# A change to a kernel

A Trainium2 kernel in Tile. Each change is traced through the code before it is run; then its result is given, and at the end why.

## The inputs

From the reference program:

~~~python
D_MODEL = 1024
BATCH = 1
SEQ = 2048
DEPTH = 1
GDN_HEADS = 8
GDN_HEAD_DIM = 128
GDN_WIDTH = GDN_HEADS * GDN_HEAD_DIM
GDN_CONV = 4
CHUNK = 64
CONV_WIDTH = 1024
SHORT_CONV = 3
MIX_WIDTH = GDN_WIDTH + CONV_WIDTH
EPS = 1e-6
PROJ_SPLITS = (
    3 * GDN_WIDTH,
    GDN_WIDTH,
    GDN_HEADS,
    GDN_HEADS,
    CONV_WIDTH,
    CONV_WIDTH,
    CONV_WIDTH,
    CONV_WIDTH,
)
PROJ_WIDTH = sum(PROJ_SPLITS)
kernel_name = "hybrid_gdn_shortconv_block"
_drawn_inputs = setup_inputs
def setup_inputs(seed: int = 0) -> dict:
    key = jax.random.key(seed)
    ks = jax.random.split(key, 12)
    f32 = jnp.float32
    x = jax.random.normal(ks[0], (BATCH, SEQ, D_MODEL), f32)
    norm_in_w = 1.0 + 0.02 * jax.random.normal(ks[1], (DEPTH, D_MODEL), f32)
    w_in = jax.random.normal(ks[2], (DEPTH, D_MODEL, PROJ_WIDTH), f32) * D_MODEL ** -0.5
    conv_qkv_w = jax.random.normal(ks[3], (DEPTH, GDN_CONV, 3 * GDN_WIDTH), f32) * GDN_CONV ** -0.5
    A_log = jnp.log(jax.random.uniform(ks[4], (DEPTH, GDN_HEADS), f32, minval=1.0, maxval=16.0))
    dt = jnp.exp(jax.random.uniform(ks[5], (DEPTH, GDN_HEADS), f32,
                                    minval=math.log(1e-3), maxval=math.log(1e-1)))
    dt_bias = dt + jnp.log(-jnp.expm1(-dt))
    gdn_norm_w = 1.0 + 0.02 * jax.random.normal(ks[6], (DEPTH, GDN_HEAD_DIM), f32)
    conv_w = jax.random.normal(ks[7], (DEPTH, SHORT_CONV, CONV_WIDTH), f32) * SHORT_CONV ** -0.5
    conv_b = 0.01 * jax.random.normal(ks[8], (DEPTH, CONV_WIDTH), f32)
    w_out = jax.random.normal(ks[9], (DEPTH, MIX_WIDTH, D_MODEL), f32) * MIX_WIDTH ** -0.5
    final_norm_w = 1.0 + 0.02 * jax.random.normal(ks[10], (D_MODEL,), f32)
    return {"x": x, "norm_in_w": norm_in_w, "w_in": w_in, "conv_qkv_w": conv_qkv_w,
            "A_log": A_log, "dt_bias": dt_bias, "gdn_norm_w": gdn_norm_w,
            "conv_w": conv_w, "conv_b": conv_b, "w_out": w_out,
            "final_norm_w": final_norm_w}
def setup_inputs(seed=0):
    import zlib
    import numpy as np
    out = dict(_drawn_inputs(seed))
    spreads = {}
    factors = {'norm_in_w': 2.811, 'gdn_norm_w': 7.763, 'conv_b': 8.0, 'final_norm_w': 2.923}
    for name, (base, spread) in spreads.items():
        noise = np.random.default_rng([zlib.crc32(name.encode()), seed]).standard_normal(out[name].shape)
        drawn = base * np.exp(spread * noise) if base else spread * noise
        out[name] = jnp.asarray(drawn.astype(out[name].dtype))
    for name, factor in factors.items():
        out[name] = (out[name] * factor).astype(out[name].dtype)
    return out
~~~

## The kernel

This version passes the check below. Lines that stand in the diff are not repeated here, as marked.

~~~python
import math
from contextlib import ExitStack
import concourse.bass as bass
import concourse.tile as tile
from concourse import mybir
from concourse.masks import make_identity
from concourse._compat import with_exitstack
F32 = mybir.dt.float32
F32R = mybir.dt.float32r
AF = mybir.ActivationFunctionType
ALU = mybir.AluOpType
P = 128
EPS = 1e-6
PSUM = bass.MemoryType.PSUM
DRAM = bass.MemoryType.DRAM
@with_exitstack
def hybrid_layer_kernel(ctx, tc, x, norm_in_w, w_in, conv_qkv_w, A_log, dt_bias, gdn_norm_w,
                        conv_w, conv_b, w_out, final_norm_w, out):
    nc = tc.nc
    PE, ACT, DVE, POOL, SP = nc.tensor, nc.scalar, nc.vector, nc.gpsimd, nc.sync
    T, D = x.shape[-2], x.shape[-1]
    H = A_log.shape[-1]
    G = conv_b.shape[-1] // P
    KD = D // P
    HALF = T // 2
    BLK = min(512, HALF)
    NB = HALF // BLK
    NC = HALF // P
    CB = BLK // P
    KM = H + G
    NW = min(512, D)
    NN = D // NW
    R = H * NC
    xf = x[0]
    w_in, w_out = w_in[0], w_out[0]
    outf = out[0]
    w_in_v = w_in.rearrange("(k p) n -> p k n", p=P)
    w_out_v = w_out.rearrange("(k p) n -> p k n", p=P)
    colq, colk, colv, colz = 0, H * P, 2 * H * P, 3 * H * P
    colba = 4 * H * P
    colb = colba + 2 * H
    colc = colb + G * P
    colh = colc + G * P
    colzc = colh + G * P
    const = ctx.enter_context(tc.tile_pool(name="const", bufs=1))
    dram = ctx.enter_context(tc.tile_pool(name="dram", bufs=1, space=DRAM))
    psd = ctx.enter_context(tc.tile_pool(name="psd", bufs=3, space=PSUM))
    pst = ctx.enter_context(tc.tile_pool(name="pst", bufs=2, space=PSUM))
    psr = ctx.enter_context(tc.tile_pool(name="psr", bufs=2, space=PSUM))
    pso = ctx.enter_context(tc.tile_pool(name="pso", bufs=1, space=PSUM))
    def ps_dense():
        return psd.tile([P, 512], F32, tag="d", name="ps_d")
    def ps_t():
        return pst.tile([P, 512], F32, tag="t", name="ps_t")
    def ps_r():
        return psr.tile([P, 512], F32, tag="r", name="ps_r")
    mixd = dram.tile([T // P, P, KM, P], F32, name="mixd")
    ident = const.tile([P, P], F32, name="ident")
    make_identity(nc, ident)
    ones = const.tile([P, P], F32, name="ones")
    POOL.memset(ones, 1.0)
    incl = const.tile([P, P], F32, name="incl")
    POOL.affine_select(out=incl, in_=ones, pattern=[[1, P]], compare_op=ALU.is_ge, fill=0.0,
                       base=0, channel_multiplier=-1)
    after = const.tile([P, P], F32, name="after")
    POOL.affine_select(out=after, in_=ones, pattern=[[-1, P]], compare_op=ALU.is_ge, fill=0.0,
                       base=-1, channel_multiplier=1)
    mid = const.tile([P, P], F32, name="mid")
    POOL.affine_select(out=mid, in_=ones, pattern=[[0, P]], compare_op=ALU.is_ge, fill=0.0,
                       base=P // 2 - 1, channel_multiplier=-1)
    cent = const.tile([P, P], F32, name="cent")
    DVE.tensor_tensor(cent, incl, mid, op=ALU.subtract)
    ncent = const.tile([P, P], F32, name="ncent")
    DVE.tensor_tensor(ncent, mid, incl, op=ALU.subtract)
    half_pow = const.tile([P, max(NC, 8)], F32, name="half_pow")
    POOL.memset(half_pow, 0.5)
    nhalf_pow = const.tile([P, max(NC, 8)], F32, name="nhalf_pow")
    POOL.memset(nhalf_pow, -0.5)
    n1, n2, n3 = 4 * 3 * H, 3 * G, G
    rows_a = const.tile([P, P], F32, name="rows_a")
    rows_b = const.tile([P, P], F32, name="rows_b")
    POOL.memset(rows_a, 0.0)
    POOL.memset(rows_b, 0.0)
    SP.dma_start(rows_b[0:KD, :], norm_in_w[0].rearrange("(t c) -> t c", c=P))
    SP.dma_start(rows_b[KD:KD + 1, :], gdn_norm_w)
    SP.dma_start(rows_a[0:n1, :], conv_qkv_w[0].rearrange("j (t c) -> (j t) c", c=P))
    SP.dma_start(rows_a[n1:n1 + n2, :], conv_w[0].rearrange("j (t c) -> (j t) c", c=P))
    SP.dma_start(rows_a[n1 + n2:n1 + n2 + n3, :], conv_b[0].rearrange("(t c) -> t c", c=P))
    cols_a = const.tile([P, P], F32, name="cols_a")
    cols_b = const.tile([P, 16], F32, name="cols_b")
    pw = ps_t()
    PE.transpose(pw[:, 0:P], rows_a, ident)
    PE.transpose(pw[:, P:2 * P], rows_b, ident)
    DVE.tensor_copy(cols_a, pw[:, 0:P])
    DVE.tensor_copy(cols_b, pw[:, P:P + 16])
    def wq(j, t):
        i = j * 3 * H + t
        return cols_a[:, i:i + 1]
    def wc(j, t):
        i = n1 + j * G + t
        return cols_a[:, i:i + 1]
    def bc(t):
        i = n1 + n2 + t
        return cols_a[:, i:i + 1]
    gnw = cols_b[:, KD:KD + 1]
    nexpA = const.tile([P, H], F32, name="nexpA")
    dtb = const.tile([P, H], F32, name="dtb")
    SP.dma_start(nexpA, A_log.to_broadcast([P, H]))
    SP.dma_start(dtb, dt_bias.to_broadcast([P, H]))
    ACT.activation(nexpA, nexpA, AF.Exp)
    DVE.tensor_scalar(nexpA, nexpA, -1.0, None, op0=ALU.mult)
    S_all = const.tile([P, H, P], F32, name="S_all")
    Wt = [const.tile([P, NC, P], F32, name=f"Wt{i}") for i in range(2)]
    for w in Wt:
        POOL.memset(w, 0.0)
    Vt = const.tile([P, NC, 64], F32, name="Vt")
    POOL.memset(Vt, 0.0)
    halo = const.tile([P, 3 * H, 3], F32, name="halo")
    POOL.memset(halo, 0.0)
    halo_c = const.tile([P, G, 2], F32, name="halo_c")
    POOL.memset(halo_c, 0.0)
    with ExitStack() as main:
# ... lines 123 to 214 stand in the diff
            DVE.tensor_tensor(s, e, ab, op=ALU.mult)
            z = small("z2")
# ... lines 217 to 293 stand in the diff
            for b in range(NB):
                sl = slice(b * CB, (b + 1) * CB)
                pk = ps_t()
                for i in range(CB):
                    PE.transpose(pk[:, i * P:(i + 1) * P], kq[:, b * CB + i, 0, :], ident)
                for i in range(CB):
# ... lines 300 to 313 stand in the diff
                    c = c0 + i
                    PE.matmul(pq[:, i * 256:(i + 1) * 256], kq[:, c, 0, :],
                              kq[:, c].rearrange("p a i -> p (a i)"), start=True, stop=True)
                for i in range(2):
                    c = c0 + i
                    DVE.scalar_tensor_tensor(
# ... lines 320 to 325 stand in the diff
                SP.dma_start(nd[a].rearrange("c r x -> r c x"), NA[r0:r0 + 32, :, 0, r0:r0 + 32])
# ... lines 327 to 346 stand in the diff
                for i in range(CB):
                    c = b * CB + i
# ... lines 349 to 354 stand in the diff
                for i in range(CB):
# ... lines 356 to 377 stand in the diff
                              W[p1:p1 + 32, c, p1:p1 + 32], start=True, stop=True)
                    if a == 0:
                        PE.matmul(pq[p1:p1 + 32, c * 32:(c + 1) * 32], W[p1:p1 + 32, c, p1:p1 + 32],
                                  Q[p1:p1 + 32, c, 0:32], start=True, stop=True)
                DVE.tensor_copy(W[p0:p0 + 32, :, p1:p1 + 32],
                                pq[p0:p0 + 32, 0:N1].rearrange("p (c i) -> p c i", i=32))
# ... lines 384 to 406 stand in the diff
                    c = b * CB + i
                    first = half == 0 and c == 0
                    r = sm.tile([P, P], F32, tag="r", name="r")
                    if first:
                        DVE.tensor_scalar(r, vp[:, c, :], -1.0, None, op0=ALU.mult)
                    else:
                        pa = ps_r()
# ... lines 414 to 493 stand in the diff
        fnw = wo.tile([P, D], F32, name="fnw")
        SP.dma_start(fnw, final_norm_w.rearrange("(a d) -> a d", a=1).to_broadcast([P, D]))
        wh, wl = [], []
        for k in range(KM):
            raw = mp.tile([P, D], F32, tag="wor", name="wor")
            SP.dma_start(raw, w_out_v[:, k, :])
            a = wo.tile([P, D], F32R, name=f"woh{k}")
            b = wo.tile([P, D], F32R, name=f"wol{k}")
            ACT.activation(a, raw, AF.Copy)
            DVE.tensor_tensor(b, raw, a, op=ALU.subtract)
            wh.append(a)
            wl.append(b)
        for t in range(T // P):
            mr = mp.tile([P, KM, P], F32, tag="mr", name="mr", bufs=1)
            SP.dma_start(mr, mixd[t])
            mh = mp.tile([P, KM, P], F32R, tag="mh", name="mh")
            ml = mp.tile([P, KM, P], F32R, tag="ml", name="ml")
            ACT.activation(mh, mr, AF.Copy)
            DVE.tensor_tensor(ml, mr, mh, op=ALU.subtract)
            xx = mp.tile([P, D], F32, tag="xo", name="xo")
            SP.dma_start(xx, xf[t * P:(t + 1) * P, :])
            for n in range(NN):
                ns = slice(n * NW, (n + 1) * NW)
                ps = ps_dense()[:, 0:NW]
                for k in range(KM):
                    PE.matmul(ps, mh[:, k, :], wh[k][:, ns], start=k == 0, stop=False)
                    PE.matmul(ps, mh[:, k, :], wl[k][:, ns], start=False, stop=False)
                    PE.matmul(ps, ml[:, k, :], wh[k][:, ns], start=False, stop=k == KM - 1)
                DVE.tensor_tensor(xx[:, ns], ps, xx[:, ns], op=ALU.add)
            ss = mp.tile([P, 1], F32, tag="fs", name="fs")
            junk = mp.tile([P, D], F32, tag="wor", name="junkf")
            ACT.activation(junk, xx, AF.Square, accum_out=ss)
            DVE.tensor_scalar(ss, ss, 1.0 / D, EPS, op0=ALU.mult, op1=ALU.add)
            rs = mp.tile([P, 1], F32, tag="fr", name="fr")
            POOL.tensor_tensor(rs, ss, nhalf_pow[:, 0:1], op=ALU.pow)
            DVE.scalar_tensor_tensor(xx, xx, rs, fnw, op0=ALU.mult, op1=ALU.mult)
            SP.dma_start(outf[t * P:(t + 1) * P, :], xx)
_INS = ["x", "norm_in_w", "w_in", "conv_qkv_w", "A_log", "dt_bias", "gdn_norm_w", "conv_w", "conv_b",
        "w_out", "final_norm_w"]
def kernel(**inputs):
    import numpy as _np
    import concourse.bacc as _bacc
    import concourse.tile as _tile
    from concourse import mybir as _mybir
    from concourse.bass_utils import run_bass_kernel_spmd as _run
    nc = _bacc.Bacc("TRN2", target_bir_lowering=False, num_devices=1)
    arrays, args = {}, []
    for name in _INS:
        a = _np.ascontiguousarray(inputs[name])
        arrays[f"in_{name}_dram"] = a
        args.append(nc.dram_tensor(f"in_{name}_dram", a.shape, _mybir.dt.from_np(a.dtype),
                                   kind="ExternalInput").ap())
    shape = inputs["x"].shape
    args.append(nc.dram_tensor("out_0_dram", shape, _mybir.dt.from_np(_np.dtype("float32")),
                               kind="ExternalOutput").ap())
    with _tile.TileContext(nc) as tc:
        hybrid_layer_kernel(tc, *args)
    r = _run(nc, [arrays], core_ids=[0])
    return r.results[0]["out_0_dram"]
~~~

## The check

Each version is built for the chip and then run in the instruction-level simulator with its race detector on. The run must end, and the outputs must be finite and agree with the reference within bounds. A version can fail by a data race, a semaphore race, a deadlock, NaN or inf, wrong values, a read of memory that it has not written, or a refusal by the build. The simulator fills memory that was never written with NaN and refuses most reads of bytes that still belong to an earlier tile. Tile gives a tile its slot at its first write; tiles of one tag take their slots in the order in which the code first writes them, while other ready work may be reordered; a deadlock over slots is found when the kernel is built.

## Change 1, to the kernel above

~~~diff
--- before.py
+++ after.py
@@ -123,92 +123,144 @@
         hp = main.enter_context(tc.tile_pool(name="hp", bufs=1))
         wst = main.enter_context(tc.tile_pool(name="wst", bufs=2))
         sm = main.enter_context(tc.tile_pool(name="sm", bufs=2))
-        tp = main.enter_context(tc.tile_pool(name="tp", bufs=5))
+        tp = main.enter_context(tc.tile_pool(name="tp", bufs=6))
         hd = main.enter_context(tc.tile_pool(name="hd", bufs=1))
+        tasks = []
+        clock = [0]
+        done = set()
+        def spawn(gen, wait=0):
+            tasks.append([clock[0] + wait, gen])
+        def slot():
+            clock[0] += 1
+            for t in list(tasks):
+                if t[0] <= clock[0]:
+                    try:
+                        t[0] = clock[0] + next(t[1])
+                    except StopIteration:
+                        tasks.remove(t)
+        def need(*keys):
+            while not all(k in done for k in keys):
+                yield 1
         def t4(name):
             return tp.tile([P, HALF + 3], F32, tag="t4", name=name)
-        def prep_h(half):
-            xh, xl = {}, {}
-            for b in range(NB):
-                xt = []
+        def norm_x(half, b, out):
+            for i in range(CB):
+                t0 = half * HALF + b * BLK + i * P
+                xx = t4("xx")[:, 0:D]
+                SP.dma_start(xx, xf[t0:t0 + P, :])
+                out.append(xx)
+            yield 2
+            for xx in out:
+                ss = sm.tile([P, 1], F32, tag="ss", name="ss", bufs=4)
+                junk = psd.tile([P, 512], F32, tag="d", name="junk")
+                s2 = sm.tile([P, 2], F32, tag="s2", name="s2", bufs=4)
+                nj = (D + 511) // 512
+                for j in range(nj):
+                    w = min(512, D - j * 512)
+                    ACT.activation(junk[:, 0:w], xx[:, j * 512:j * 512 + w], AF.Square,
+                                   accum_out=s2[:, j:j + 1])
+                if nj == 2:
+                    DVE.tensor_tensor(ss, s2[:, 0:1], s2[:, 1:2], op=ALU.add)
+                    DVE.tensor_scalar(ss, ss, 1.0 / D, EPS, op0=ALU.mult, op1=ALU.add)
+                else:
+                    DVE.tensor_scalar(ss, s2[:, 0:1], 1.0 / D, EPS, op0=ALU.mult, op1=ALU.add)
+                rs = sm.tile([P, 1], F32, tag="rs", name="rs", bufs=4)
+                POOL.tensor_tensor(rs, ss, nhalf_pow[:, 0:1], op=ALU.pow)
+                yield 1
+                DVE.tensor_scalar(xx, xx, rs, None, op0=ALU.mult)
+        def trans_x(b, xt, xs):
+            xh, xl = xs
+            for k in range(KD):
+                pt = ps_t()
                 for i in range(CB):
-                    t0 = half * HALF + b * BLK + i * P
-                    xx = t4("xx")[:, 0:D] if D <= HALF + 3 else tp.tile([P, D], F32, tag="xbig", name="xx")
-                    SP.dma_start(xx, xf[t0:t0 + P, :])
-                    ss = sm.tile([P, 1], F32, tag="ss", name="ss", bufs=4)
-                    junk = wst.tile([P, D], F32, tag="junk", name="junk", bufs=1)
-                    ACT.activation(junk, xx, AF.Square, accum_out=ss)
-                    DVE.tensor_scalar(ss, ss, 1.0 / D, EPS, op0=ALU.mult, op1=ALU.add)
-                    rs = sm.tile([P, 1], F32, tag="rs", name="rs", bufs=4)
-                    POOL.tensor_tensor(rs, ss, nhalf_pow[:, 0:1], op=ALU.pow)
-                    DVE.tensor_scalar(xx, xx, rs, None, op0=ALU.mult)
-                    xt.append(xx)
-                for k in range(KD):
-                    pt = ps_t()
-                    for i in range(CB):
-                        PE.transpose(pt[:, i * P:(i + 1) * P], xt[i][:, k * P:(k + 1) * P], ident)
-                    hh = hp.tile([P, BLK], F32R, tag=f"xh{k}_{b}", name="hh")
-                    hl = hp.tile([P, BLK], F32R, tag=f"xl{k}_{b}", name="hl")
-                    ACT.activation(hh, pt[:, 0:BLK], AF.Copy, scale=cols_b[:, k:k + 1])
-                    DVE.scalar_tensor_tensor(hl, pt[:, 0:BLK], cols_b[:, k:k + 1], hh,
-                                             op0=ALU.mult, op1=ALU.subtract)
-                    xh[k, b], xl[k, b] = hh, hl
-            return xh, xl
-        def load_w(col):
-            raw = wst.tile([P, KD, P], F32, tag="wr", name="raw")
-            SP.dma_start(raw, w_in_v[:, :, col:col + P])
-            wh = wst.tile([P, KD, P], F32R, tag="wh", name="wh")
-            wl = wst.tile([P, KD, P], F32R, tag="wl", name="wl")
-            ACT.activation(wh, raw, AF.Copy)
-            DVE.tensor_tensor(wl, raw, wh, op=ALU.subtract)
-            return wh, wl
+                    PE.transpose(pt[:, i * P:(i + 1) * P], xt[i][:, k * P:(k + 1) * P], ident)
+                hh = hp.tile([P, BLK], F32R, tag=f"xh{k}_{b}", name="hh")
+                hl = hp.tile([P, BLK], F32R, tag=f"xl{k}_{b}", name="hl")
+                ACT.activation(hh, pt[:, 0:BLK], AF.Copy, scale=cols_b[:, k:k + 1])
+                DVE.scalar_tensor_tensor(hl, pt[:, 0:BLK], cols_b[:, k:k + 1], hh,
+                                         op0=ALU.mult, op1=ALU.subtract)
+                xh[k, b], xl[k, b] = hh, hl
+        def run(gen):
+            for _ in gen:
+                pass
+        raws, splits = {}, {}
+        def fetch(i):
+            if i < len(cols):
+                col, ba = cols[i]
+                raw = wst.tile([P, KD, P], F32, tag="wr", name="raw")
+                if ba:
+                    SP.dma_start(raw[:, :, 0:2 * H], w_in_v[:, :, colba:colba + 2 * H])
+                    POOL.memset(raw[:, :, 2 * H:P], 0.0)
+                else:
+                    SP.dma_start(raw, w_in_v[:, :, col:col + P])
+                raws[i] = raw
+        def split(i):
+            if i < len(cols):
+                raw, ba = raws.pop(i), cols[i][1]
+                wh = wst.tile([P, KD, P], F32R, tag="wh", name="wh")
+                ACT.activation(wh, raw, AF.Copy)
+                yield 1
+                if ba:
+                    DVE.tensor_tensor(wh[:, :, 2 * H:4 * H], raw[:, :, 0:2 * H], wh[:, :, 0:2 * H],
+                                      op=ALU.subtract)
+                    wl = None
+                else:
+                    wl = wst.tile([P, KD, P], F32R, tag="wl", name="wl")
+                    DVE.tensor_tensor(wl, raw, wh, op=ALU.subtract)
+                splits[i] = (wh, wl)
+        cur = [0]
+        def next_w():
+            i = cur[0]
+            cur[0] += 1
+            while i not in splits:
+                slot()
+            w = splits.pop(i)
+            fetch(i + 2)
+            spawn(split(i + 1), 1)
+            return w
         def dense(w, b, xs):
             xh, xl = xs
             wh, wl = w
             ps = ps_dense()
+            mm = []
             for k in range(KD):
-                PE.matmul(ps[:, 0:BLK], wh[:, k, :], xh[k, b], start=k == 0, stop=False)
-                PE.matmul(ps[:, 0:BLK], wh[:, k, :], xl[k, b], start=False, stop=False)
-                PE.matmul(ps[:, 0:BLK], wl[:, k, :], xh[k, b], start=False, stop=k == KD - 1)
+                mm += [(wh, k, xh), (wh, k, xl)] + ([(wl, k, xh)] if wl is not None else [])
+            for n, (w_, k, x_) in enumerate(mm):
+                PE.matmul(ps[:, 0:BLK], w_[:, k, :], x_[k, b], start=n == 0, stop=n == len(mm) - 1)
+                if n % 8 == 7 and n + 1 < len(mm):
+                    slot()
             return ps[:, 0:BLK]
         def gates(half, xs):
-            xh, xl = xs
-            raw = wst.tile([P, KD, P], F32, tag="wr", name="raw")
-            SP.dma_start(raw[:, :, 0:2 * H], w_in_v[:, :, colba:colba + 2 * H])
-            POOL.memset(raw[:, :, 2 * H:P], 0.0)
-            wab = wst.tile([P, KD, P], F32R, tag="wh", name="wab")
-            ACT.activation(wab, raw, AF.Copy)
-            DVE.tensor_tensor(wab[:, :, 2 * H:4 * H], raw[:, :, 0:2 * H], wab[:, :, 0:2 * H],
-                              op=ALU.subtract)
+            w = next_w()
             rows = t4("rows")
             for b in range(NB):
-                ps = ps_dense()
-                for k in range(KD):
-                    PE.matmul(ps[:, 0:BLK], wab[:, k, :], xh[k, b], start=k == 0, stop=False)
-                    PE.matmul(ps[:, 0:BLK], wab[:, k, :], xl[k, b], start=False, stop=k == KD - 1)
-                ACT.activation(rows[0:4 * H, b * BLK:(b + 1) * BLK], ps[0:4 * H, 0:BLK], AF.Copy)
+                ps = dense(w, b, xs)
+                ACT.activation(rows[0:4 * H, b * BLK:(b + 1) * BLK], ps[0:4 * H, :], AF.Copy)
+                slot()
+            spawn(gates_post(half, rows), 1)
+        def gates_post(half, rows):
             pt = ps_t()
             for c in range(NC):
                 PE.transpose(pt[:, c * 4 * H:(c + 1) * 4 * H], rows[0:4 * H, c * P:(c + 1) * P],
                              ident[0:4 * H, 0:4 * H])
             ptv = pt[:, 0:NC * 4 * H].rearrange("p (c j) -> p c j", j=4 * H)
-            lo = sm.tile([P, NC, 2 * H], F32, tag="lo", name="lo")
+            lo = sm.tile([P, NC, 2 * H], F32, tag="lo", name="lo", bufs=1)
             DVE.tensor_copy(lo, ptv[:, :, 2 * H:4 * H])
-            def small(name):
-                return sm.tile([P, H, NC], F32, tag=name, name=name)
-            tmp = sm.tile([P, 2 * H, NC], F32, tag="batmp", name="batmp")
+            def small(name, bufs=1):
+                return sm.tile([P, H, NC], F32, tag=name, name=name, bufs=bufs)
+            tmp = sm.tile([P, 2 * H, NC], F32, tag="batmp", name="batmp", bufs=1)
             DVE.tensor_tensor(tmp.rearrange("p h c -> p c h"), ptv[:, :, 0:2 * H], lo, op=ALU.add)
-            beta = small("beta")
-            ACT.activation(beta, tmp[:, 0:H, :], AF.Exp, scale=-1.0)
-            DVE.tensor_scalar(beta, beta, 1.0, None, op0=ALU.add)
-            DVE.reciprocal(beta, beta)
+            yield 1
             y = small("y")
             DVE.tensor_tensor(y, tmp[:, H:2 * H, :], dtb.unsqueeze(2).to_broadcast([P, H, NC]),
                               op=ALU.add)
             ab = small("ab")
             DVE.scalar_tensor_tensor(ab, y, -1.0, y, op0=ALU.mult, op1=ALU.max)
+            beta = small("beta", 2)
+            ACT.activation(beta, tmp[:, 0:H, :], AF.Exp, scale=-1.0)
             e = small("e")
             ACT.activation(e, ab, AF.Exp, scale=-1.0)
+            yield 1
             DVE.tensor_scalar(ab, e, 2.0, None, op0=ALU.add)
             DVE.reciprocal(ab, ab)
             s = small("s")
@@ -217,77 +269,112 @@
             DVE.tensor_tensor(z, s, s, op=ALU.mult)
             p = small("poly")
             DVE.tensor_scalar(p, z, 1.0 / 15, 1.0 / 13, op0=ALU.mult, op1=ALU.add)
+            yield 1
             for d in (11, 9, 7, 5, 3, 1):
                 DVE.tensor_tensor(p, p, z, op=ALU.mult)
                 DVE.tensor_scalar(p, p, 1.0 / d, None, op0=ALU.add)
+            yield 1
             DVE.scalar_tensor_tensor(p, s, 2.0, p, op0=ALU.mult, op1=ALU.mult)
             DVE.scalar_tensor_tensor(p, y, 0.0, p, op0=ALU.max, op1=ALU.add)
             g = small("g")
             DVE.tensor_tensor(g, p, nexpA.unsqueeze(2).to_broadcast([P, H, NC]), op=ALU.mult)
+            DVE.tensor_scalar(beta, beta, 1.0, None, op0=ALU.add)
+            DVE.reciprocal(beta, beta)
+            yield 2
             gv = g.rearrange("p h c -> p (h c)")
             pg = ps_t()
             for i, m in enumerate((incl, after, ones, ncent)):
                 PE.matmul(pg[:, i * R:(i + 1) * R], m, gv, start=True, stop=True)
-            dec = sm.tile([P, 3, H, NC], F32, tag="dec", name="dec")
-            ACT.activation(dec.rearrange("p a h c -> p (a h c)"), pg[:, 0:3 * R], AF.Exp)
-            ngc = small("ngc")
-            DVE.tensor_copy(ngc.rearrange("p h c -> p (h c)"), pg[:, 3 * R:4 * R])
             pr = ps_t()
             PE.matmul(pr[0:R, 0:P], gv, cent, start=True, stop=True)
             PE.matmul(pr[0:R, P:2 * P], gv, incl, start=True, stop=True)
-            grow = sm.tile([R, 2, P], F32, tag="grow", name="grow")
+            yield 1
+            dec = sm.tile([P, 3, H, NC], F32, tag="dec", name="dec")
+            ACT.activation(dec.rearrange("p a h c -> p (a h c)"), pg[:, 0:3 * R], AF.Exp)
+            ngc = small("ngc", 2)
+            DVE.tensor_copy(ngc.rearrange("p h c -> p (h c)"), pg[:, 3 * R:4 * R])
+            grow = sm.tile([R, 2, P], F32, tag="grow", name="grow", bufs=1)
             DVE.tensor_copy(grow[:, 0, :], pr[0:R, 0:P])
             ACT.activation(grow[:, 1, :], pr[0:R, P:2 * P], AF.Exp)
+            yield 1
             gd = dram.tile([2, H, NC, P], F32, tag=f"gd{half}", name="gd")
             SP.dma_start(gd.rearrange("a h c i -> (h c) a i"), grow)
-            return beta, dec, ngc, gd
-        def conv_head(half, h, xs, which, kq, vT):
-            col, t = {"k": (colk, H + h), "q": (colq, h), "v": (colv, 2 * H + h)}[which]
-            col = col + h * P
-            w = load_w(col)
-            raw = t4("craw")
-            POOL.tensor_copy(raw[:, 0:3], halo[:, t, :])
-            for b in range(NB):
-                ps = dense(w, b, xs)
-                ACT.activation(raw[:, 3 + b * BLK:3 + (b + 1) * BLK], ps, AF.Copy)
+            gts[half] = (beta, dec, ngc, gd)
+            done.add(("g", half))
+        gts = {}
+        def conv_post(half, h, t, raw, which, st):
             if half == 0:
-                POOL.tensor_copy(halo[:, t, :], raw[:, HALF:HALF + 3])
+                DVE.tensor_copy(halo[:, t, :], raw[:, HALF:HALF + 3])
             acc = t4("cacc")[:, 0:HALF]
             DVE.tensor_scalar(acc, raw[:, 3:3 + HALF], wq(3, t), None, op0=ALU.mult)
+            yield 1
             for j in (2, 1, 0):
                 DVE.scalar_tensor_tensor(acc, raw[:, j:j + HALF], wq(j, t), acc,
                                          op0=ALU.mult, op1=ALU.add)
-            accv = acc.rearrange("p (c i) -> p c i", i=P)
+                yield 1
             if which == "v":
-                ACT.activation(vT, acc, AF.Silu)
+                ACT.activation(acc, acc, AF.Silu)
+                st["v"] = acc
             else:
-                ACT.activation(kq[:, :, 0 if which == "k" else 1, :], accv, AF.Silu)
-        def dense_head(half, h, xs):
-            kq = hd.tile([P, NC, 2, P], F32, tag="kq", name="kq", bufs=2)
-            vT = hd.tile([P, HALF], F32, tag="vT", name="vT")
+                ACT.activation(st["kq"][:, :, 0 if which == "k" else 1, :],
+                               acc.rearrange("p (c i) -> p c i", i=P), AF.Silu)
+            done.add((which, half, h))
+        def conv_head(half, h, xs, which, st):
+            t = {"k": H + h, "q": h, "v": 2 * H + h}[which]
+            w = next_w()
+            raw = t4("craw")
+            if half == 0:
+                DVE.memset(raw[:, 0:3], 0.0)
+            else:
+                DVE.tensor_copy(raw[:, 0:3], halo[:, t, :])
+            for b in range(NB):
+                ps = dense(w, b, xs)
+                ACT.activation(raw[:, 3 + b * BLK:3 + (b + 1) * BLK], ps, AF.Copy)
+                slot()
+            spawn(conv_post(half, h, t, raw, which, st), 0)
+        def wait_for(*keys):
+            while not all(k in done for k in keys):
+                slot()
+        def head(half, h, xs):
+            idx = half * H + h
+            if idx >= 2:
+                wait_for(("rec", idx - 2))
+            st = {"kq": hd.tile([P, NC, 2, P], F32, tag="kq", name="kq", bufs=2)}
+            for which in ("k", "q", "v"):
+                conv_head(half, h, xs, which, st)
+                if which == "k":
+                    spawn(gdn(half, h, st), 1)
+            return st
+        def zhead(half, h, xs, st):
+            idx = half * H + h
+            if idx:
+                wait_for(*[("on", idx - 1, b) for b in range(NB)], ("mix", idx - 1))
             zs = hd.tile([P, HALF], F32, tag="zs", name="zs")
-            for which in ("k", "q", "v"):
-                conv_head(half, h, xs, which, kq, vT)
-            w = load_w(colz + h * P)
+            w = next_w()
             for b in range(NB):
                 ps = dense(w, b, xs)
                 ACT.activation(zs[:, b * BLK:(b + 1) * BLK], ps, AF.Silu)
-            return kq, vT, zs
-        def gdn_pre(half, h, gt, kq, vT):
-            beta, dec, ngc, gd = gt
+                slot()
+            st["z"] = zs
+            done.add(("z", half, h))
+        def gdn(half, h, st):
+            idx = half * H + h
+            yield from need(("g", half))
+            if idx:
+                yield from need(("na", idx - 1))
+            kq = st["kq"]
+            beta, dec, ngc, gd = gts[half]
             E = hd.tile([P, NC, P], F32, tag="E", name="E")
             SP.dma_start(E, gd[0, h:h + 1].to_broadcast([P, NC, P]))
-            qs = hd.tile([P, NC, P], F32, tag="qs", name="qs")
-            SP.dma_start(qs, gd[1, h:h + 1].to_broadcast([P, NC, P]))
+            yield 2
             POOL.affine_select(out=E, in_=E, pattern=[[0, NC], [1, P]], compare_op=ALU.is_ge,
                                fill=-1e30, base=0, channel_multiplier=-1)
-            for c in range(NC):
-                ACT.activation(E[:, c, :], E[:, c, :], AF.Exp, bias=ngc[:, h, c:c + 1])
+            yield from need(("k", half, h))
+            yield 1
             kss = sm.tile([P, NC], F32, tag="kss", name="kss")
             qss = sm.tile([P, NC], F32, tag="qss", name="qss")
             junk = sm.tile([P, P], F32, tag="junk2", name="junk2", bufs=1)
-            kst = hd.tile([P, NC, P], F32, tag="kst", name="kst")
-            vp = hd.tile([P, NC, P], F32, tag="vp", name="vp", bufs=2)
+            kst = hd.tile([P, NC, P], F32, tag="kst", name="kst", bufs=2)
             cj = sm.tile([P, NC], F32, tag="cj", name="cj")
             ce = sm.tile([P, NC], F32, tag="ce", name="ce")
             rn = sm.tile([P, NC], F32, tag="rn", name="rn")
@@ -300,14 +387,20 @@
                     c = b * CB + i
                     ACT.activation(junk, pk[:, i * P:(i + 1) * P], AF.Square,
                                    accum_out=kss[:, c:c + 1])
+                yield 1
                 DVE.tensor_scalar(rn[:, sl], kss[:, sl], EPS, None, op0=ALU.add)
                 DVE.reciprocal(cj[:, sl], rn[:, sl])
                 DVE.tensor_tensor(cj[:, sl], cj[:, sl], beta[:, h, sl], op=ALU.mult)
                 DVE.tensor_tensor(ce[:, sl], cj[:, sl], dec[:, 1, h, sl], op=ALU.mult)
                 DVE.tensor_tensor(kst[:, sl, :], pk[:, 0:BLK].rearrange("p (c i) -> p c i", i=P),
                                   ce[:, sl].unsqueeze(2).to_broadcast([P, CB, P]), op=ALU.mult)
-                POOL.tensor_tensor(rn[:, sl], rn[:, sl], half_pow[:, 0:CB], op=ALU.pow)
-            NA = hd.tile([P, NC, 2, P], F32, tag="NA", name="NA")
+                yield 1
+            for c in range(NC):
+                ACT.activation(E[:, c, :], E[:, c, :], AF.Exp, bias=ngc[:, h, c:c + 1])
+            POOL.tensor_tensor(rn, rn, half_pow[:, 0:NC], op=ALU.pow)
+            yield from need(("q", half, h))
+            yield 1
+            NA = hd.tile([P, NC, 2, P], F32, tag="NA", name="NA", bufs=2)
             for c0 in range(0, NC, 2):
                 pq = ps_t()
                 for i in range(2):
@@ -320,6 +413,10 @@
                         NA[:, c], pq[:, i * 256:(i + 1) * 256].rearrange("p (a i) -> p a i", a=2),
                         cj[:, c:c + 1], E[:, c, :].unsqueeze(1).to_broadcast([P, 2, P]),
                         op0=ALU.mult, op1=ALU.mult)
+                yield 1
+            done.add(("na", idx))
+            if idx:
+                yield from need(("w", idx - 1))
             nd = dram.tile([4, NC, 32, 32], F32, tag="nd", name="nd", bufs=2)
             for a in range(4):
                 r0 = a * 32
@@ -327,20 +424,16 @@
             npart = 4 * NC
             nb = hd.tile([npart, 32, 32], F32, tag="nb", name="nb")
             SP.dma_start(nb.rearrange("p r x -> p (r x)"), nd.rearrange("a c r x -> (a c) (r x)"))
-            tmp = hd.tile([npart, 16 * 16], F32, tag="nbt", name="nbt")
-            for m in range(30, 0, -1):
-                n = 31 - m
-                tv = tmp[:, 0:m * n].rearrange("p (r x) -> p r x", x=n)
-                POOL.tensor_tensor(tv, nb[:, 0:m, m:m + 1].to_broadcast([npart, m, n]),
-                                   nb[:, m:m + 1, m + 1:32].to_broadcast([npart, m, n]), op=ALU.mult)
-                POOL.tensor_tensor(nb[:, 0:m, m + 1:32], nb[:, 0:m, m + 1:32], tv, op=ALU.subtract)
-            POOL.memset(nb.rearrange("p r x -> p (r x)")[:, 0:1024:33], -1.0)
-            wd = dram.tile([4, NC, 32, 32], F32, tag="wd", name="wd", bufs=2)
-            SP.dma_start(wd.rearrange("a c r x -> (a c) (r x)"), nb.rearrange("p r x -> p (r x)"))
-            W = Wt[h % 2]
-            for a in range(4):
-                r0 = a * 32
-                SP.dma_start(W[r0:r0 + 32, :, r0:r0 + 32], wd[a].rearrange("c r x -> r c x"))
+            W = Wt[idx % 2]
+            spawn(invert(nb, W, ("w", idx)), 3)
+            if idx:
+                yield from need(("rec", idx - 1))
+            qs = hd.tile([P, NC, P], F32, tag="qs", name="qs")
+            SP.dma_start(qs, gd[1, h:h + 1].to_broadcast([P, NC, P]))
+            yield from need(("v", half, h))
+            yield 1
+            vp = hd.tile([P, NC, P], F32, tag="vp", name="vp")
+            vT = st["v"]
             for b in range(NB):
                 sl = slice(b * CB, (b + 1) * CB)
                 pv = ps_t()
@@ -349,6 +442,7 @@
                     PE.transpose(pv[:, i * P:(i + 1) * P], vT[:, c * P:(c + 1) * P], ident)
                 DVE.tensor_tensor(vp[:, sl, :], pv[:, 0:BLK].rearrange("p (c i) -> p c i", i=P),
                                   rn[:, sl].unsqueeze(2).to_broadcast([P, CB, P]), op=ALU.mult)
+                yield 1
                 pq = ps_t()
                 for i in range(CB):
                     PE.transpose(pq[:, i * P:(i + 1) * P], kq[:, b * CB + i, 1, :], ident)
@@ -356,22 +450,29 @@
                     c = b * CB + i
                     ACT.activation(junk, pq[:, i * P:(i + 1) * P], AF.Square,
                                    accum_out=qss[:, c:c + 1])
+                yield 1
             DVE.tensor_scalar(qss, qss, EPS, EPS * P, op0=ALU.add, op1=ALU.mult)
-            POOL.tensor_tensor(qs, qs, kq[:, :, 1, :], op=ALU.mult)
+            DVE.tensor_tensor(qs, qs, kq[:, :, 1, :], op=ALU.mult)
+            yield from need(("w", idx))
             V = Vt
-            for a, q0 in ((0, 0), (1, 32), (2, 0)):
+            for a, q0 in ((0, 0), (2, 0), (1, 32)):
                 r0 = a * 32
                 DVE.transpose(V[r0:r0 + 32, :, q0:q0 + 32], W[r0:r0 + 32, :, r0:r0 + 32])
+            yield 1
             Q = hd.tile([P, NC, 64], F32, tag="Q", name="Q")
             N1 = NC * 32
+            pqs = {}
             for a in (0, 2):
                 p0, p1 = a * 32, a * 32 + 32
-                pq = ps_t()
+                pq = pqs[a] = ps_t()
                 for c in range(NC):
                     PE.matmul(pq[p1:p1 + 32, c * 32:(c + 1) * 32], NA[p0:p0 + 32, c, 0, p1:p1 + 32],
                               V[p0:p0 + 32, c, 0:32], start=True, stop=True)
                 ACT.activation(Q[p1:p1 + 32, :, 0:32],
                                pq[p1:p1 + 32, 0:N1].rearrange("p (c i) -> p c i", i=32), AF.Copy)
+            yield 1
+            for a in (0, 2):
+                p0, p1 = a * 32, a * 32 + 32
                 pq = ps_t()
                 for c in range(NC):
                     PE.matmul(pq[p0:p0 + 32, c * 32:(c + 1) * 32], Q[p1:p1 + 32, c, 0:32],
@@ -384,23 +485,21 @@
                 if a == 0:
                     ACT.activation(V[p1:p1 + 32, :, 0:32],
                                    pq[p1:p1 + 32, 0:N1].rearrange("p (c i) -> p c i", i=32), AF.Copy)
+            yield 1
             pq = ps_t()
             for c in range(NC):
                 PE.matmul(pq[64:128, c * 64:(c + 1) * 64], NA[0:64, c, 0, 64:128], V[0:64, c, :],
                           start=True, stop=True)
             ACT.activation(Q[64:128], pq[64:128, 0:NC * 64].rearrange("p (c i) -> p c i", i=64), AF.Copy)
+            yield 1
             pq = ps_t()
             for c in range(NC):
                 PE.matmul(pq[0:64, c * 64:(c + 1) * 64], Q[64:128, c, :], W[64:128, c, 64:128],
                           start=True, stop=True)
             DVE.tensor_copy(W[0:64, :, 64:128], pq[0:64, 0:NC * 64].rearrange("p (c i) -> p c i", i=64))
-            return NA, W, kst, vp, qs, qss
-        def gdn_rec(half, h, gt, kq, zs, pre):
-            NA, W, kst, vp, qs, qss = pre
-            beta, dec, ngc, gd = gt
+            yield 1
             S = S_all[:, h, :]
             oss = sm.tile([P, NC], F32, tag="oss", name="oss")
-            junk = sm.tile([P, P], F32, tag="junk2", name="junk2", bufs=1)
             for b in range(NB):
                 po = pso.tile([P, CB, P], F32, tag="o", name="po")
                 for i in range(CB):
@@ -414,80 +513,165 @@
                         PE.matmul(pa[:, 0:P], kq[:, c, 0, :], S, start=True, stop=True)
                         DVE.scalar_tensor_tensor(r, pa[:, 0:P], dec[:, 0, h, c:c + 1], vp[:, c, :],
                                                  op0=ALU.mult, op1=ALU.subtract)
+                        PE.matmul(po[:, i, :], qs[:, c, :], S, start=True, stop=False)
+                    yield 1
                     pu = ps_r()
                     PE.matmul(pu[:, 0:P], W[:, c, :], r, start=True, stop=True)
                     u = sm.tile([P, P], F32, tag="u", name="u")
                     ACT.activation(u, pu[:, 0:P], AF.Copy)
-                    if not first:
-                        PE.matmul(po[:, i, :], qs[:, c, :], S, start=True, stop=False)
+                    yield 1
                     pe = ps_r()
                     PE.matmul(pe[:, 0:P], kst[:, c, :], u, start=True, stop=True)
-                    PE.matmul(po[:, i, :], NA[:, c, 1, :], u, start=first, stop=True)
                     if first:
                         DVE.tensor_copy(S, pe[:, 0:P])
                     else:
                         DVE.scalar_tensor_tensor(S, S, dec[:, 2, h, c:c + 1], pe[:, 0:P],
                                                  op0=ALU.mult, op1=ALU.add)
-                sl = slice(b * CB, (b + 1) * CB)
-                for i in range(CB):
-                    c = b * CB + i
-                    ACT.activation(junk, po[:, i, :], AF.Square, accum_out=oss[:, c:c + 1])
-                DVE.scalar_tensor_tensor(oss[:, sl], oss[:, sl], 1.0 / P, qss[:, sl],
-                                         op0=ALU.mult, op1=ALU.add)
-                POOL.tensor_tensor(oss[:, sl], oss[:, sl], nhalf_pow[:, 0:CB], op=ALU.pow)
-                on = hd.tile([P, CB, P], F32, tag="on", name="on")
-                DVE.tensor_tensor(on, po, oss[:, sl].unsqueeze(2).to_broadcast([P, CB, P]), op=ALU.mult)
-                pt = ps_t()
-                for i in range(CB):
-                    PE.transpose(pt[:, i * P:(i + 1) * P], on[:, i, :], ident)
-                mx = hd.tile([P, BLK], F32, tag="mx", name="mx")
-                DVE.scalar_tensor_tensor(mx, pt[:, 0:BLK], gnw, zs[:, b * BLK:(b + 1) * BLK],
-                                         op0=ALU.mult, op1=ALU.mult)
-                t0 = half * NC + b * CB
-                SP.dma_start(mixd[t0:t0 + CB, :, h, :].rearrange("t p i -> p t i"),
-                             mx.rearrange("p (t i) -> p t i", i=P))
+                    PE.matmul(po[:, i, :], NA[:, c, 1, :], u, start=first, stop=True)
+                    yield 1
+                if b == NB - 1:
+                    done.add(("rec", idx))
+                spawn(gdn_post(half, h, b, po, oss, qss, st), 1)
+                yield from need(("on", idx, b))
+        def gdn_post(half, h, b, po, oss, qss, st):
+            sl = slice(b * CB, (b + 1) * CB)
+            idx = half * H + h
+            junk = sm.tile([P, P], F32, tag="junk2", name="junk2", bufs=1)
+            for i in range(CB):
+                c = b * CB + i
+                ACT.activation(junk, po[:, i, :], AF.Square, accum_out=oss[:, c:c + 1])
+            DVE.scalar_tensor_tensor(oss[:, sl], oss[:, sl], 1.0 / P, qss[:, sl],
+                                     op0=ALU.mult, op1=ALU.add)
+            POOL.tensor_tensor(oss[:, sl], oss[:, sl], nhalf_pow[:, 0:CB], op=ALU.pow)
+            yield 1
+            on = hd.tile([P, CB, P], F32, tag="on", name="on")
+            DVE.tensor_tensor(on, po, oss[:, sl].unsqueeze(2).to_broadcast([P, CB, P]), op=ALU.mult)
+            done.add(("on", idx, b))
+            yield from need(("z", half, h))
+            yield 1
+            zs = st["z"]
+            pt = ps_t()
+            for i in range(CB):
+                PE.transpose(pt[:, i * P:(i + 1) * P], on[:, i, :], ident)
+            zb = zs[:, b * BLK:(b + 1) * BLK]
+            DVE.scalar_tensor_tensor(zb, pt[:, 0:BLK], gnw, zb, op0=ALU.mult, op1=ALU.mult)
+            yield 1
+            t0 = half * NC + b * CB
+            SP.dma_start(mixd[t0:t0 + CB, :, h, :].rearrange("t p i -> p t i"),
+                         zb.rearrange("p (t i) -> p t i", i=P))
+            if b == NB - 1:
+                done.add(("mix", idx))
+        def invert(nb, W, key):
+            npart = 4 * NC
+            tmp = hd.tile([npart, 16 * 16], F32, tag="nbt", name="nbt")
+            for m in range(30, 0, -1):
+                n = 31 - m
+                tv = tmp[:, 0:m * n].rearrange("p (r x) -> p r x", x=n)
+                POOL.tensor_tensor(tv, nb[:, 0:m, m:m + 1].to_broadcast([npart, m, n]),
+                                   nb[:, m:m + 1, m + 1:32].to_broadcast([npart, m, n]), op=ALU.mult)
+                POOL.tensor_tensor(nb[:, 0:m, m + 1:32], nb[:, 0:m, m + 1:32], tv, op=ALU.subtract)
+                if m % 2 == 0:
+                    yield 1
+            POOL.memset(nb.rearrange("p r x -> p (r x)")[:, 0:1024:33], -1.0)
+            wd = dram.tile([4, NC, 32, 32], F32, tag="wd", name="wd", bufs=2)
+            SP.dma_start(wd.rearrange("a c r x -> (a c) (r x)"), nb.rearrange("p r x -> p (r x)"))
+            for a in range(4):
+                r0 = a * 32
+                SP.dma_start(W[r0:r0 + 32, :, r0:r0 + 32], wd[a].rearrange("c r x -> r c x"))
+            yield 3
+            done.add(key)
         def conv_group(half, g, xs):
             cs = t4("cs")
-            w = load_w(colc + g * P)
+            w = next_w()
             for b in range(NB):
                 ps = dense(w, b, xs)
                 ACT.activation(cs[:, b * BLK:(b + 1) * BLK], ps, AF.Copy)
-            w = load_w(colh + g * P)
+                slot()
+            w = next_w()
             pp = t4("pp")
-            POOL.tensor_copy(pp[:, 0:2], halo_c[:, g, :])
+            if half == 0:
+                DVE.memset(pp[:, 0:2], 0.0)
+            else:
+                DVE.tensor_copy(pp[:, 0:2], halo_c[:, g, :])
             for b in range(NB):
                 ps = dense(w, b, xs)
                 DVE.tensor_tensor(pp[:, 2 + b * BLK:2 + (b + 1) * BLK], ps,
                                   cs[:, b * BLK:(b + 1) * BLK], op=ALU.mult)
-            if half == 0:
-                POOL.tensor_copy(halo_c[:, g, :], pp[:, HALF:HALF + 2])
+                slot()
             y = t4("yy")[:, 0:HALF]
-            DVE.tensor_scalar(y, pp[:, 2:2 + HALF], wc(2, g), bc(g), op0=ALU.mult, op1=ALU.add)
-            for j in (1, 0):
-                DVE.scalar_tensor_tensor(y, pp[:, j:j + HALF], wc(j, g), y, op0=ALU.mult, op1=ALU.add)
-            w = load_w(colb + g * P)
+            def taps():
+                if half == 0:
+                    DVE.tensor_copy(halo_c[:, g, :], pp[:, HALF:HALF + 2])
+                DVE.tensor_scalar(y, pp[:, 2:2 + HALF], wc(2, g), bc(g), op0=ALU.mult, op1=ALU.add)
+                for j in (1, 0):
+                    yield 1
+                    DVE.scalar_tensor_tensor(y, pp[:, j:j + HALF], wc(j, g), y,
+                                             op0=ALU.mult, op1=ALU.add)
+                done.add(("y", half, g))
+            spawn(taps())
+            w = next_w()
             for b in range(NB):
                 ps = dense(w, b, xs)
+                while ("y", half, g) not in done:
+                    slot()
                 DVE.tensor_tensor(y[:, b * BLK:(b + 1) * BLK], ps, y[:, b * BLK:(b + 1) * BLK],
                                   op=ALU.mult)
-            w = load_w(colzc + g * P)
+                slot()
+            w = next_w()
             zc = t4("zc")[:, 0:HALF]
             for b in range(NB):
                 ps = dense(w, b, xs)
                 ACT.activation(zc[:, b * BLK:(b + 1) * BLK], ps, AF.Silu)
-            DVE.tensor_tensor(y, y, zc, op=ALU.mult)
-            SP.dma_start(mixd[half * NC:(half + 1) * NC, :, H + g, :].rearrange("t p i -> p t i"),
-                         y.rearrange("p (t i) -> p t i", i=P))
+                slot()
+            def fin():
+                DVE.tensor_tensor(y, y, zc, op=ALU.mult)
+                yield 1
+                SP.dma_start(mixd[half * NC:(half + 1) * NC, :, H + g, :].rearrange("t p i -> p t i"),
+                             y.rearrange("p (t i) -> p t i", i=P))
+            spawn(fin())
+        plan = []
         for half in range(2):
-            xs = prep_h(half)
-            gt = gates(half, xs)
+            plan.append(("x", half, 0))
+            plan.append(("ba", half, 0))
             for i in range(max(H, G)):
-                if i < H:
-                    kq, vT, zs = dense_head(half, i, xs)
-                    pre = gdn_pre(half, i, gt, kq, vT)
-                    gdn_rec(half, i, gt, kq, zs, pre)
-                if i < G:
-                    conv_group(half, i, xs)
+                lead = [("h", half, i)] if i < H else []
+                conv = [("c", half, i)] if i < G else []
+                if half == 1 and H > 1 and G > 1:
+                    conv = [("c", half, i - 1)] if 1 <= i <= G else []
+                plan += lead + conv + ([("z", half, i)] if i < H else [])
+            if half == 1 and H > 1 and G > 1:
+                plan.append(("c", half, G - 1))
+        cols = []
+        for kind, half, i in plan:
+            if kind == "ba":
+                cols.append((colba, True))
+            elif kind == "h":
+                cols += [(c + i * P, False) for c in (colk, colq, colv)]
+            elif kind == "z":
+                cols.append((colz + i * P, False))
+            elif kind == "c":
+                cols += [(c + i * P, False) for c in (colc, colh, colb, colzc)]
+        fetch(0)
+        fetch(1)
+        spawn(split(0))
+        sts = {}
+        for kind, half, i in plan:
+            if kind == "x":
+                xs = ({}, {})
+                for b in range(NB):
+                    xt = []
+                    run(norm_x(half, b, xt))
+                    trans_x(b, xt, xs)
+            elif kind == "ba":
+                gates(half, xs)
+            elif kind == "h":
+                sts[i] = head(half, i, xs)
+            elif kind == "z":
+                zhead(half, i, xs, sts[i])
+            elif kind == "c":
+                conv_group(half, i, xs)
+        while tasks:
+            slot()
     with ExitStack() as tail:
         wo = tail.enter_context(tc.tile_pool(name="wo", bufs=1))
         mp = tail.enter_context(tc.tile_pool(name="mp", bufs=2))
~~~

### Trace

1. The hunks, in order.
- Hunk 1: `tp` gets 6 bufs. A trace-time scheduler (`spawn`, `slot`, `need`) is added. `norm_x` squares into a PSUM `junk` of tag "d" with a new `s2`. Weights go through `fetch`/`split`/`next_w` (tags wr, wh, wl). `dense` calls `slot()` inside its accumulation group. The gate tags drop to 1 buf.
- Hunk 2: `gates_post` gets yields. `conv_post` keeps v in a t4 tile. `head`, `zhead` and `gdn` are new. `kst` gets 2 bufs. `junk2` stays at 1 buf.
- Hunk 3: the `E` exp and the `rn` pow move after the k loop. `NA` gets 2 bufs.
- Hunk 4: ("na", idx) is set and ("w", idx-1) is awaited.
- Hunk 5: the inversion moves to `invert`. `qs` and `vp` (1 buf) move behind ("rec", idx-1).
- Hunks 6 to 8: yields are added, the `qs` multiply moves to DVE, the transposes are reordered, and `gdn_rec` is merged into `gdn`.
- Hunk 9: the `po` matmuls are reordered. `gdn_post` has its own `junk2` tile and writes into `zs`. `conv_group` is deferred in parts, and the plan loop is new.

2. Constants: D=1024, KD=8, HALF=1024, BLK=512, NB=2, NC=8, CB=4, H=G=8.

3. Does SBUF still fit? The changes per partition are:
- `wst` loses `junk`: -4096 B.
- `tp` gains one slot of 4108 B, padded to 4128 B.
- `hd`: vT -4096, mx -2048, vp -4096, kst +4096, NA +8192, net +2048.
- `sm`: lo -512, batmp -512, seven small tags -1792, grow -1024, s2 +128, net -3712.

The total is -4096+4128+2048-3712 = -1632 B, so the kernel shrinks. The PSUM pools stay at 3+2+2+1 = 8 banks.

4. Are the new operands legal? `ACT.activation(junk[:, 0:w], ..., accum_out=s2[:, j:j + 1])` writes fp32 into PSUM, a 4-byte dtype, which the Trainium skill's page "PSUM — Partial Sum Buffer" permits for ScalarE. Columns 0 and 1 of `s2` are both written (nj=2) before the add. `DVE.memset` and the DVE halo copies act on SBUF. The new DVE instructions take at most one PSUM tensor input. `halo` is written in half 0 and read in half 1.

5. Do the accumulation groups survive the interleaving? The `slot()` calls in `dense` emit matmuls into other PSUM tiles, which sit in other banks. In `po`, chunk i has `qs` with `start=True`, then `NA[:, c, 1, :]` with `start=first`, before chunk i+1 opens. Only `pu` and `pe` lie between, in `psr`. One group is open per bank at any time.

6. The clock for head 0. A dense block costs 3 slots (n=7, n=15, and the trailing one), so a weight costs 6. A ba block costs 2. Tasks run in spawn order within a slot.
- `split(0)` ends at 2 and `gates` ends at 6. `gates_post` runs at 7, 8, 9, 10, 11, 13, 14, 15 and sets ("g",0) at 15.
- k runs 6→12 and is done at 17. q runs 12→18 and is done at 23. v runs 18→24 and is done at 29.
- `gdn(0,0)`: E DMA at 15, k loop 18–21, q seen at 24, NA 25–28, ("na",0) at 29, `invert` due at 32.
- v is seen at 30, the vp/q loop runs 31–34, `qss` at 35.
- `invert` yields 15 times (32–46), issues its DMAs at 47 and sets ("w",0) at 50, seen at 51.
- The block merge runs 51–55. The recurrence starts at 56 with 3 slots per chunk, so chunk 3 ends at 67.
- At 68 `gdn_post(b=0)` is spawned. Its squares come at 69, `on` at 70, and `pt = ps_t()` with the transposes at 71, since z is done by then.
- Chunks 4–7 run 71–82, and ("rec",0) is set at 83.

7. The clock for the main thread and head 1. `conv_group` runs 24→49, with one extra slot waiting for ("y",0,0) at 39. `zhead` runs 49→55. Head 1's k runs 55→61 and is done at 66. `gdn(0,1)` starts at 62, finds ("g",0) and ("na",0) set, sees k at 66, and at 67 writes `ACT.activation(junk, pk[...], AF.Square, accum_out=kss...)`. Call this tile J1.

8. How long does J1 live? `gdn` allocates one `junk = sm.tile([P, P], F32, tag="junk2", name="junk2", bufs=1)` and uses it again in the q loop: `ACT.activation(junk, pq[:, i * P:(i + 1) * P], AF.Square, accum_out=qss...)`. That loop now lies behind `yield from need(("rec", idx - 1))`. With ("rec",0) at 83, `pv` comes at 84, `pq` and its squares at 85, and the second pair at 86 and 87. J1 holds the only `junk2` slot from 67 to 87.

9. Does another `junk2` tile fall inside that span? `gdn_post(0,0,0)` allocates `tag="junk2", bufs=1` and first writes it at 69. Call this J2. It follows J1 in tag order and needs J1's slot. Tile may reorder ready work, so the question is whether J1's last writes can be pulled ahead of J2. The chain is:
- J2's squares wait for the release of J1.
- The release of J1 needs the q squares at 85 and 87, which read their `pq` tiles.
- Those `pq` tiles have tag "t". Tiles of one tag are first written in code order, so they follow `pt` of `gdn_post`, written at 71.
- The first write of `pt` is `PE.transpose(pt[...], on[:, i, :], ident)`, which reads `on`.
- `on` is `po` times `oss[:, sl]`, and `oss` is the `accum_out` of J2's squares.

J2 therefore waits on itself, and no reordering breaks the cycle.

10. Would a miscount of a few slots remove it? Suppose J1 began after 69. Then `gdn_post(b=1)` still allocates a `junk2` tile at 84, long after J1's first write. Its `on` comes at 85 and its `pt` at 86, ahead of the second `pq` at 87. The same cycle forms there. In the passing version the `junk2` tile of `gdn_pre` finished before `gdn_rec` allocated its own, so the overlap is new.

11. The remaining places.
- The Python scheduler: each awaited key is set by a task spawned earlier, and `zhead` waits only on the previous head, so tracing moves forward in the span traced.
- `on` (1 buf): the transposes of b=0 at 71 precede the b=1 write at 85.
- `pso` (1 buf): `need(("on", idx, b))` precedes the next `po`.
- `pg` and `pr` occupy both "t" slots from 13 to 14. Their readers at 14 need no further "t" tile.
- `W = Wt[idx % 2]`: `head` waits for ("rec", idx-2) before that head's `gdn` is spawned.
- t4 pressure later in the plan is not counted in full. A shortage there could also be a slot deadlock.
- The body of the transpose and matmul lines between hunks is printed unchanged and alters none of this.

12. Weighing. Space shrinks, the operands checked are legal, and the PSUM groups stay separate. The `junk2`/"t" cycle follows from trace order alone and is already present at heads 0 and 1, on every schedule. A slot deadlock is found at build time, before any simulated read or value check. The forecast is a deadlock reported while the kernel is built.

Verdict before the run: it deadlocks (chance of passing: 5 in 100).

### Result

The version deadlocked.

~~~text
DeadlockException: Deadlock detected!
Tile qs_1762 (needed by I-1763, InstDMACopy from kernel.py::432) is waiting for a slot of tag 'qs' (without tag= or offset=, a tile's tag is its name) of pool 'hd' (bufs=1); all of that tag's slots are held by qs_825.
Tile E_2254 (needed by I-2255, InstDMACopy from kernel.py::368) is waiting for a slot of tag 'E' (without tag= or offset=, a tile's tag is its name) of pool 'hd' (bufs=1); all of that tag's slots are held by E_1361.
Tile junk2_1497 (needed by I-1498, InstActivation from kernel.py::542) is waiting for a slot of tag 'junk2' (without tag= or offset=, a tile's tag is its name) of pool 'sm' (bufs=1); all of that tag's slots are held by junk2_1440.
Tile po_1530 (needed by I-1535, InstMatmult from kernel.py::516) is waiting for a slot of tag 'o' of pool 'pso' (bufs=1); all of that tag's slots are held by po_1269.
Tile zs_2013 (needed by I-2050, InstActivation from kernel.py::356) is waiting for a slot of tag 'zs' (without tag= or offset=, a tile's tag is its name) of pool 'hd' (bufs=1); all of that tag's slots are held by zs_1120.
Tile kq_2147 (needed by I-2317, InstActivation from kernel.py::319) is waiting for a slot of tag 'kq' (without tag= or offset=, a tile's tag is its name) of pool 'hd' (bufs=2); all of that tag's slots are held by kq_1254, kq_433.
Tile wh_3058 (needed by I-3059, InstActivation from kernel.py::201) is waiting for a slot of tag 'wh' (without tag= or offset=, a tile's tag is its name) of pool 'wst' (bufs=2); all of that tag's slots are held by wh_2842, wh_2919.
Tile raw_3126 (needed by I-3127, InstDMACopy from kernel.py::195) is waiting for a slot of tag 'wr' of pool 'wst' (bufs=2); all of that tag's slots are held by raw_2907, raw_3041.
Tile ps_d_2965 (needed by I-2966, InstMatmult from kernel.py::229) is waiting for a slot of tag 'd' of pool 'psd' (bufs=3); all of that tag's slots are held by ps_d_2016, ps_d_2072, ps_d_2909.
[cut]
~~~

## Trying a fix

Steps 8 and 9 found it: junk2_1497, wanted by I-1498, is J2, and junk2_1440 is J1, kept across the `need(("rec", idx - 1))` wait. The repair takes a fresh `junk2` tile per block in both loops, with no yield between its writes.

~~~diff
--- before.py
+++ after.py
@@ -374,5 +374,4 @@
             kss = sm.tile([P, NC], F32, tag="kss", name="kss")
             qss = sm.tile([P, NC], F32, tag="qss", name="qss")
-            junk = sm.tile([P, P], F32, tag="junk2", name="junk2", bufs=1)
             kst = hd.tile([P, NC, P], F32, tag="kst", name="kst", bufs=2)
             cj = sm.tile([P, NC], F32, tag="cj", name="cj")
@@ -381,4 +380,5 @@
             for b in range(NB):
                 sl = slice(b * CB, (b + 1) * CB)
+                junk = sm.tile([P, P], F32, tag="junk2", name="junk2", bufs=1)
                 pk = ps_t()
                 for i in range(CB):
@@ -444,4 +444,5 @@
                                   rn[:, sl].unsqueeze(2).to_broadcast([P, CB, P]), op=ALU.mult)
                 yield 1
+                junk = sm.tile([P, P], F32, tag="junk2", name="junk2", bufs=1)
                 pq = ps_t()
                 for i in range(CB):
~~~

Every `junk2` tile is now written within one slot, so each is finished in trace order before the next is first written, and `gdn_post` no longer waits on later squares. No tag gains a slot and SBUF is unchanged. By count, t4 stays within 6 live tiles, including the crossing into half 1, and `kst`, `NA`, `zs` and `on` are freed before reuse. The cut message may still hide a second shortage, which is the main risk. Chance of passing: 84 in 100.

The patched version passed the check.

The run confirms that this version, with each `junk2` tile written within one slot of the trace, clears the build, and that no second shortage was hidden; it does not confirm the forecast's t4 count, and the patched version was not run on a chip. The patch cures the fault for the check. It gives up no part of the change: the interleaving and the single `junk2` buffer both stay. The two new allocations were not tested separately.

## Why change 1 failed

Two rules decide: by the check's own, tiles of one tag are first written in code order, and Tile frees a slot only after its tile's last access. Write-only scratch is held by it too. The edge through tag "t" rests on the printed lines, not on the message. Before the change the heads ran serially, so the `junk2` tile of `gdn_pre` had its last write before `gdn_rec` allocated one.

On a chip. The build stops while the instructions are being ordered, so no program exists and nothing reaches a chip.

The trace in hindsight. The forecast was right. Step 9 decided it, and the slots 67, 69, 71, 85 and 87 recount correctly. The patched version, which splits only the `junk2` tile of `gdn`, builds and passes.

Step 5's "Only `pu` and `pe` lie between" is false: two yields lie there, so `dense` and other tasks also emit matmuls, into other PSUM tiles. Step 11's "each awaited key is set by a task spawned earlier" is false: ("z", half, h) is set by `zhead` on the main thread, and the `conv_post` tasks that set the q and v keys are spawned after `gdn`. Step 1's "The gate tags drop to 1 buf" is too wide: `beta`, `ngc` and `dec` keep 2. None of these changes the finding.

Step 11 left t4 pressure uncounted. The patched version leaves `tp` at 6 bufs and builds, so t4 causes no slot deadlock in this plan.

To carry over. When serial stages become interleaved generators, list the first and last access of the tiles of each tag, write-only scratch included. Check whether the code first writes more tiles of a tag inside such a span than its `bufs` leaves free (at `bufs=1`, one is enough), and whether a holder's last access depends on such a waiting tile, through data or through the slot order of another tag.
